# Transformer layer: conditioned norm, two attentions, product-key retrieval, expert mixture

A Trainium2 kernel in raw Bass, and a series of changes to it. Each change is traced through the code, then its result is given.

The kernel runs one layer in phases, each a block in which the engines follow their own streams and meet only through counted semaphores. Outside `build_ada`, weight tiles pass through `WeightStream`: the sync queue fills four `raw` slots, the pool engine splits each tile into `hi` and `lo`, and the PE multiplies three products of the split weights and activations into PSUM. The attention phases form scores, exponentials, transposed probabilities and value products across the eight entries of `c.bank`, with the PE, scalar and vector engines handing each bank on by semaphore. After retrieval, `build_gates` builds the gate matrix from one-hot products slot by slot, and `build_experts` streams the expert tiles and gates each hidden chunk. Semaphores such as `used`, `product` and `kept` get an initial increment equal to the buffer depth, so the first waits pass.

## The inputs

The reference program's inputs, by name, type and shape:

~~~text
x_prompt: float32 [1, 512, 2048]
x_sample: float32 [8, 16, 2048]
c_prompt: float32 [1, 2048]
c_sample: float32 [8, 2048]
cache_fox_k: float32 [1, 8, 1024, 8, 128]
cache_fox_v: float32 [1, 8, 1024, 8, 128]
cache_fox_logf: float32 [1, 8, 1024, 8]
cache_band_k: float32 [1, 8, 512, 8, 128]
cache_band_v: float32 [1, 8, 512, 8, 128]
w_ada: float32 [1, 2048, 12288]
b_ada: float32 [1, 12288]
norm_mix: float32 [1, 2048]
norm_ffn: float32 [1, 2048]
w_in: float32 [1, 2048, 10248]
b_forget: float32 [1, 8]
rel_bias: float32 [1, 8, 257]
w_branch_fox: float32 [1, 1024, 2048]
w_branch_band: float32 [1, 1024, 2048]
w_out: float32 [1, 2048, 2048]
w_query: float32 [1, 2048, 2048]
sub_keys: float32 [1, 8, 2, 128, 128]
expert_u: float32 [1, 16384, 2048]
expert_v: float32 [1, 16384, 2048]
norm_final: float32 [2048]
~~~

## The kernel

This version passes the check below. Parts that the changes do not touch are left out, as marked.

~~~python
from contextlib import ExitStack
import numpy as np
import concourse.bass as bass
from concourse import mybir
F32 = mybir.dt.float32
F32R = mybir.dt.float32r
U32 = mybir.dt.uint32
ALU = mybir.AluOpType
ACT = mybir.ActivationFunctionType
AX = mybir.AxisListType
P = 128
D = 2048
DC = D // P
TP = 512
NB, TS = 8, 16
T = TP + NB * TS
TT = T // P
HALF = T // 2
KT = 8
NC9 = 1 + NB
H = 8
HD = 128
PAST = 1024
BW = 512
REL = 128
NREL = 2 * REL + 1
RPAD = 400
QK_SCALE = HD ** -0.5
EPS = 1e-6
NEG = -1e30
LOWEST = -3e38
NKEY = 128
TOPK = 16
GROUP = 8
NGROUP = NKEY // GROUP
GB = 32
NGB = T // GB
RAW, SPLIT = 4, 2
class Chip:
    def __init__(self, nc, ctx):
# ... lines 41 to 43 left out
        self.passed = nc.alloc_semaphore(name="passed")
# ... lines 45 to 55 left out
        self.scores = ctx.enter_context(nc.psum_tensor("scores", [P, 3 * 512], F32))
        rest = ctx.enter_context(nc.psum_tensor("rest", [P, 5 * 512], F32))
        self.bank = [self.scores[:, b * 512:(b + 1) * 512] for b in range(3)]
        self.bank += [rest[:, b * 512:(b + 1) * 512] for b in range(5)]
    def sb(self, name, shape, dt, ctx=None):
        return (ctx or self.ctx).enter_context(self.nc.sbuf_tensor(name, shape, dt))
    def sem(self, name):
        handle = self.nc.alloc_semaphore(name=name)
        self.phase_sems.append(handle)
        return handle
# ... lines 66 to 104 left out
def build_ada(c, w_ada, b_ada, cond):
    nc = c.nc
    NW = 6 * D // 512
    KQ = DC // RAW
    FB = 512 // P
# ... lines 110 to 121 left out
            def _(sp):
                sp.dma_start(cond_in[:], cond).then_inc(small_in, 16)
                sp.dma_start(bias[:], b_ada).then_inc(small_in, 16)
                def load(i, first):
                    for s in range(2 * RAW):
                        if not first:
                            sp.wait_ge(tile_used, i * (2 * RAW) + (s + 1 - 2 * RAW))
                        sp.dma_start(ring[:, s], w_ada[i * (2 * RAW) + s]).then_inc(loaded[s], 16)
                first_then_loop(sp, NW * RAW // (2 * RAW), load)
            @block.scalar
            def _(act):
                act.wait_ge(small_in, 32)
                act.activation(cond_act[:], cond_in[:], ACT.Silu).then_inc(cond_ready, 1)
# ... lines 135 to 182 left out
def build_norm(c, name, x_dram, gain, scale_row, shift_row, out_dram=None):
    nc = c.nc
    with ExitStack() as tmp:
# ... lines 186 to 197 left out
        with nc.Block() as block:
            @block.sync
            def _(sp):
                sp.dma_start(gains[:], gain).then_inc(sem["gain_in"], 16)
                if x_dram is not None:
                    for q in range(4):
                        sp.dma_start(c.acc[:, 4 * q:4 * q + 4, :],
                                     x_dram[4 * q:4 * q + 4].rearrange("k p t -> p k t")).then_inc(x_in[q], 16)
                if out_dram is not None:
                    with sp.Fori(0, DC // 2) as i:
                        for b in range(2):
                            sp.wait_ge(sem["normed"], i * 2 + (b + 1))
                            sp.dma_start(out_dram[i * 2 + b], value[:, b, :]).then_inc(stored[b], 16)
                    for b in range(2):
                        sp.wait_ge(stored[b], 16 * (DC // 2))
# ... lines 213 to 236 left out
            def _(pe):
                for k in range(DC):
                    pe.wait_ge(sem["squared"], k + 1)
                    for h in range(2):
                        mm = pe.matmul(sums[h], c.ones[:], square[:, k % 2, h * HALF:(h + 1) * HALF],
                                       start=(k == 0), stop=(k == DC - 1))
                    mm.then_inc(sem["summed"], 1)
            @block.vector
            def _(dve):
# ... lines 246 to 268 left out
                with dve.Fori(0, DC // 2) as i:
                    for b in range(2):
# ... lines 271 to 273 left out
                        dve.wait_ge(sem["lo"], k + 1)
                        dve.tensor_tensor(normed[:, b, :], c.acc[:, k, :], rstd[:], ALU.mult).then_inc(sem["normed"], 1)
                        dve.wait_ge(sem["normed"], k + 1)
                        dve.tensor_tensor(val, row, mult[:, k, 1:NC9].unsqueeze(2).broadcast_to([P, NB, TS]),
                                          ALU.mult).then_inc(sem["sample_a"], 1)
                        dve.wait_ge(sem["sample_a"], k + 1)
                        dve.tensor_tensor(val, val, c.ada[:, k + shift_row * DC, 1:NC9].unsqueeze(2).broadcast_to([P, NB, TS]),
                                          ALU.add).then_inc(sem["sample"], 1)
                        dve.wait_ge(sem["sample"], k + 1)
                        dve.wait_ge(sem["hi"], k + 1)
                        dve.tensor_tensor(c.act_lo[:, k, :], value[:, b, :], c.act_hi[:, k, :].bitcast(F32),
                                          ALU.subtract).then_inc(sem["lo"], 1)
class WeightStream:
    def __init__(self, c, tmp, name):
# ... lines 288 to 295 left out
    def load_four(self, sp, tiles, n):
        for s in range(RAW):
            sp.wait_ge(self.split, n + (s + 1))
            sp.dma_start(self.raw[:, s], tiles[n + s]).then_inc(self.loaded[s], 16)
    def load(self, sp, tiles, count):
        with sp.Fori(0, count // RAW) as i:
            self.load_four(sp, tiles, i * RAW)
    def divide(self, pool, count):
        pool.sem_inc(self.split, RAW)
        pool.sem_inc(self.used, SPLIT)
        with pool.Fori(0, count // RAW) as i:
            for s in range(RAW):
                n = i * RAW + s
                pool.wait_ge(self.loaded[s], i * 16 + 16)
                pool.wait_ge(self.used, n + 1)
                own_instruction(self.c, pool)
                pool.tensor_copy(self.hi[s % SPLIT][:], self.raw[:, s]).then_inc(self.rounded, 1)
                pool.wait_ge(self.rounded, n + 1)
                pool.tensor_tensor(self.lo[s % SPLIT][:], self.raw[:, s],
                                   self.hi[s % SPLIT][:].bitcast(F32), ALU.subtract).then_inc(self.split, 1)
    def multiply(self, pe, n, slot, out, x_hi, x_lo, k0, start, stop, chunk_ready=None):
        pe.wait_ge(self.split, n + (1 + RAW))
        for k in range(KT):
            if chunk_ready is not None:
                pe.wait_ge(chunk_ready, k0 + k + 1)
            hi, lo = (w[slot][:, k * P:(k + 1) * P] for w in (self.hi, self.lo))
            for j, (w, x) in enumerate(((hi, x_hi), (hi, x_lo), (lo, x_hi))):
                for h in range(2):
                    mm = pe.matmul(out[h], w, x[:, k0 + k, h * HALF:(h + 1) * HALF],
                                   start=(start and k == 0 and j == 0), stop=(stop and k == KT - 1 and j == 2))
        mm.then_inc(self.used, 1)
def build_projection(c, w_heads, w_forget, b_forget, proj, logf):
    nc = c.nc
    NM = 6 * H
# ... lines 330 to 344 left out
            def _(sp):
                sp.dma_start(fw[:], w_forget).then_inc(small_in, 16)
                sp.dma_start(fb[:], b_forget).then_inc(small_in, 16)
                ws.load(sp, w_heads, 2 * NM)
                sp.wait_ge(fstep, 5)
                sp.dma_start(logf.rearrange("(t p) h -> p t h", p=P), lg[:]).then_inc(fstored, 16)
                sp.wait_ge(fstored, 16)
            @block.gpsimd
            def _(pool):
                ws.divide(pool, 2 * NM)
            @block.tensor
            def _(pe):
                pe.wait_ge(fw_ready, 1)
                for t in range(TT):
                    for k in range(DC):
                        xh, xl = (x[:, k, t * P:(t + 1) * P] for x in (c.act_hi, c.act_lo))
                        for j, (x, w) in enumerate(((xh, fw_hi), (xh, fw_lo), (xl, fw_hi))):
                            mm = pe.matmul(c.bank[4][:, t * H:(t + 1) * H], x, w[:, k, :],
                                           start=(k == 0 and j == 0), stop=(k == DC - 1 and j == 2))
                mm.then_inc(forget, 1)
                with pe.Fori(0, NM // 2) as i:
                    for b in range(2):
                        m = i * 2 + b
                        pe.wait_ge(half0, m + 1)
                        pe.wait_ge(half1, m + 1)
                        for kh in range(2):
                            ws.multiply(pe, m * 2 + kh, kh, out[b], c.act_hi, c.act_lo, kh * KT, kh == 0, kh == 1)
# ... lines 372 to 415 left out
def build_forget_sums(c, logf, cache_logf, negf_p, negf_s):
    nc = c.nc
    NK = PAST // P
# ... lines 419 to 429 left out
            def _(pool):
                pool.memset(triangle[:], -1.0).then_inc(filled, 1)
                pool.wait_ge(filled, 1)
                pool.affine_select(out=triangle[:], in_=triangle[:], compare_op=ALU.is_ge, fill=0.0, base=0,
                                   pattern=[[1, P + PAST]], channel_multiplier=-1).then_inc(made, 1)
            @block.sync
            def _(sp):
                sp.dma_start(lp[:], logf[0:TP].rearrange("(t p) h -> p t h", p=P)).then_inc(small_in, 16)
                sp.dma_start(ls[:], cache_logf).then_inc(small_in, 16)
                sp.dma_start(ln[:], logf[TP:T].rearrange("(b i) h -> i b h", i=TS)).then_inc(small_in, 16)
                sp.wait_ge(copied, 2)
                sp.dma_start(negf_p, out_p[:]).then_inc(stored, 16)
                sp.dma_start(negf_s, out_s[:]).then_inc(stored, 16)
                sp.wait_ge(stored, 32)
# ... lines 444 to 462 left out
            def _(dve):
                dve.wait_ge(summed, 1)
                dve.tensor_copy(out_p[:], c.bank[3][0:H, :]).then_inc(copied, 1)
                dve.wait_ge(summed, 2)
                for b in range(2):
                    dve.tensor_copy(out_s[:, b * 512:(b + 1) * 512], c.bank[b][0:NB * H, :])
                dve.tensor_copy(out_s[:, PAST:PAST + TS], c.bank[2][0:NB * H, 0:TS]).then_inc(copied, 1)
def build_prompt_attention(c, name, proj, base, yt, negf_p=None, rel=None):
    nc = c.nc
    NQ = TP // P
    with ExitStack() as tmp:
# ... lines 474 to 489 left out
        with nc.Block() as block:
            @block.sync
            def _(sp):
                if rel is None:
                    sp.dma_start(bias[:], negf_p.rearrange("h t -> (h t)").unsqueeze(0)).then_inc(sem["bias_in"], 16)
                else:
                    row = rel.shape[1]
                    sp.dma_start(bias[:], bass.AP(tensor=rel.tensor, offset=rel.offset + RPAD - (TP - P - REL) - (P - 1),
                                                  ap=[[1, P], [row, H], [1, TP]])).then_inc(sem["bias_in"], 16)
                def load(i, first):
                    for b in range(2):
                        if not first:
                            sp.wait_ge(sem["turned"], (i * 2 + (b - 2)) * NQ + NQ)
                        for j in range(3):
                            sp.dma_start(qkv[:, b, j], proj[i * 2 + (base + j * H + b), :, 0:TP]).then_inc(loaded[b], 16)
                first_then_loop(sp, H // 2, load)
            if rel is not None:
                @block.gpsimd
                def _(pool):
                    pool.wait_ge(sem["bias_in"], 16)
                    pool.memset(bias[P // 2:P, :, TP - P // 2:TP], NEG).then_inc(sem["bias_ready"], 1)
            @block.tensor
            def _(pe):
                if rel is None:
                    pe.wait_ge(sem["bias_in"], 16)
                else:
                    pe.wait_ge(sem["bias_ready"], 1)
                def head(i, first):
                    for b in range(2):
                        h = i * 2 + b
                        pe.wait_ge(loaded[b], i * 48 + 48)
                        pe.wait_ge(sem["q"], h + 1)
                        for t in range(NQ):
                            n = (t + 1) * P
                            if not (first and b == 0):
                                pe.wait_ge(sem["exped"], (h - 1) * NQ + (t + 1))
                            out = c.bank[t][:, 0:n]
                            if rel is None:
                                pe.matmul(c.bank[t][:, t * P:n], c.ident[:], c.causal[:], start=True, stop=False,
                                          skip_group_check=True)
                            pe.matmul(out, q[:, b, t * P:(t + 1) * P], qkv[:, b, 1, 0:n], start=(rel is not None), stop=False,
# ... lines 531 to 539 left out
                        for k in range(NQ):
                            mm = pe.transpose(c.bank[4][:, k * P:(k + 1) * P], qkv[:, b, 2, k * P:(k + 1) * P], c.ident[:])
                        mm.then_inc(sem["v_turned"], 1)
                        for t in range(NQ):
                            r = h * NQ + t
                            pe.wait_ge(sem["prob"], r + 1)
                            if not (first and b == 0 and t < 2):
                                pe.wait_ge(sem["prob_t"], r - 1)
                            for k in range(t + 1):
                                mm = pe.transpose(c.bank[5 + t % 2][:, k * P:(k + 1) * P], prob[:, t, k * P:(k + 1) * P], c.ident[:])
                            mm.then_inc(sem["turned"], 1)
                def values(h, used):
                    pe.wait_ge(sem["prob_t"], h * NQ + NQ)
                    pe.wait_ge(sem["v"], h + 1)
                    if used:
                        pe.wait_ge(sem["y"], h)
                    for k in reversed(range(NQ)):
                        mm = pe.matmul(c.bank[7][:, k * P:TP], v[:, k, :], prob_t[:, k, k * P:TP],
                                       start=(k == NQ - 1), stop=(k == 0), skip_group_check=True)
                    mm.then_inc(sem["y_product"], 1)
# ... lines 560 to 614 left out
            def _(pool):
                with pool.Fori(0, H // 2) as i:
                    for b in range(2):
                        pool.wait_ge(sem["y"], i * 2 + (b + 1))
                        pool.dma_start(yt[i * 2 + b, :, 0:TP], y[:, b]).then_inc(stored[b], 16)
                for b in range(2):
                    pool.wait_ge(stored[b], 16 * (H // 2))
def build_sample_attention(c, name, proj, base, yt, past, k_cache, v_cache, negf_s=None, rel=None):
    nc = c.nc
    L = past + TS
    NK = past // P
    NT = H * past // 2048
    HT = H // NT
    KV = NK // NT
    NBK = past // 512
    with ExitStack() as tmp:
# ... lines 631 to 654 left out
        with nc.Block() as block:
# ... lines 656 to 683 left out
            @block.gpsimd
            def _(pool):
                pool.memset(q_pad[:], 0.0).then_inc(sem["zeroed"], 1)
            @block.tensor
            def _(pe):
                if rel is not None:
                    pe.wait_ge(sem["bias_in"], 16 * H)
                def sequence(b, first):
                    pe.wait_ge(sem["picked"], b * 3 + 3)
                    for s in range(NT):
                        pe.wait_ge(k_in[s], b * 16 + 16)
                        for hh in range(HT):
                            h = s * HT + hh
                            for j in range(NBK):
                                mm = pe.matmul(s_bank(j)[:], q_flat[:, h * P:(h + 1) * P],
                                               k_ring[:, s, hh, j * 512:(j + 1) * 512], start=(h == 0), stop=False,
                                               skip_group_check=True)
                            pe.matmul(s_bank(NBK)[:, 0:TS], q_flat[:, h * P:(h + 1) * P], k_new[:, h, :],
                                      start=(h == 0), stop=False, skip_group_check=True)
# ... lines 703 to 705 left out
                    rows = c.head_rows[:].rearrange("k h i -> k (h i)") if rel is None else c.flip[:]
                    for j in range(NBK):
                        pe.matmul(s_bank(j)[:], rows, bias[:, j * 512:(j + 1) * 512], start=False, stop=True, skip_group_check=True)
                    mm = pe.matmul(s_bank(NBK)[:, 0:TS], rows, bias[:, past:L], start=False, stop=(rel is not None),
                                   skip_group_check=True)
                    if rel is None:
                        mm = pe.matmul(s_bank(NBK)[:, 0:TS], c.query_rows[:].rearrange("k h i -> k (h i)"),
                                       c.causal[0:TS, 0:TS], start=False, stop=True, skip_group_check=True)
                    mm.then_inc(sem["scores"], 1)
                    if not first:
                        pe.wait_ge(sem["prob_t"], b * (NBK + 1))
                    for h in range(H):
                        mm = pe.transpose(c.bank[3 + h // 4][0:TS, (h % 4) * HD:(h % 4 + 1) * HD], v_new[:, h, :], c.ident[:])
                    mm.then_inc(sem["v_turned"], 1)
                    if not first:
                        values(b - 1, b - 1)
                    pe.wait_ge(sem["prob"], b + 1)
                    pe.wait_ge(sem["v_rows"], b + 1)
                    for k in range(NK):
                        mm = pe.transpose(c.bank[3 + k // 4][:, (k % 4) * P:(k % 4 + 1) * P], prob[:, k * P:(k + 1) * P], c.ident[:])
                        if k % 4 == 3:
                            mm.then_inc(sem["turned"], 1)
                    pe.transpose(c.bank[5][0:TS, 0:P], prob[:, past:L], c.ident[:]).then_inc(sem["turned"], 1)
                    if not first:
                        turn_back(b - 1)
                def values(b, kept):
                    if not (isinstance(kept, int) and kept == 0):
                        pe.wait_ge(sem["y"], kept)
                    for n, k in enumerate([NK, *range(NK)]):
                        if k < NK and k % KV == 0:
                            pe.wait_ge(v_in[k // KV], b * 16 + 16)
                        for h in range(H):
                            out = c.bank[6 + h // 4][0:TS, (h % 4) * HD:(h % 4 + 1) * HD]
                            if k < NK:
                                lhs, rhs = prob_t[:, k, h * TS:(h + 1) * TS], v_ring[:, k // KV, k % KV, h * HD:(h + 1) * HD]
                            else:
                                lhs, rhs = prob_t[0:TS, k, h * TS:(h + 1) * TS], v_rows[:, h * HD:(h + 1) * HD]
                            mm = pe.matmul(out, lhs, rhs, start=(n == 0 and h % 4 == 0), stop=(n == NK), skip_group_check=True)
                        if k == NK:
                            mm.then_inc(sem["v_rows_used"], 1)
                        elif k % KV == KV - 1:
                            mm.then_inc(sem["v_used"], 1)
                def turn_back(b):
                    pe.wait_ge(sem["o_rows"], b + 1)
                    own_instruction(c, pe)
                    for h in range(H):
                        mm = pe.transpose(c.bank[6][:, h * TS:(h + 1) * TS], o_rows[:, h * HD:(h + 1) * HD],
                                          c.ident[0:TS, 0:TS])
                    mm.then_inc(sem["o_turned"], 1)
                sequence(0, True)
                sequence(1, False)
                with pe.Fori(2, NB) as b:
                    sequence(b, False)
                pe.wait_ge(sem["prob_t"], NB * (NBK + 1))
                values(NB - 1, NB - 1)
                turn_back(NB - 1)
            @block.scalar
            def _(act):
                def sequence(b, first):
                    act.wait_ge(sem["maxed"], b + 1)
                    if not first:
                        act.wait_ge(sem["turned"], b * (NBK + 1))
                    act.activation(prob[:], c.scores[:, 0:L], ACT.Exp, bias=stat[:, 0:1],
                                   accum_out=stat[:, 1:2]).then_inc(sem["exped"], 1)
                    act.wait_ge(sem["v_turned"], b + 1)
                    if not first:
                        act.wait_ge(sem["v_rows_used"], b)
                    act.activation(v_rows[:, 0:512], c.bank[3][0:TS, :], ACT.Copy)
                    act.activation(v_rows[:, 512:1024], c.bank[4][0:TS, :], ACT.Copy).then_inc(sem["v_rows"], 1)
                    for j in range(NBK):
                        act.wait_ge(sem["turned"], b * (NBK + 1) + (j + 1))
                        act.activation(prob_t[:, 4 * j:4 * j + 4, :].rearrange("p k q -> p (k q)"), c.bank[3 + j][:],
                                       ACT.Copy).then_inc(sem["prob_t"], 1)
                    act.wait_ge(sem["turned"], b * (NBK + 1) + (NBK + 1))
                    act.activation(prob_t[0:TS, NK, :], c.bank[5][0:TS, 0:P], ACT.Copy).then_inc(sem["prob_t"], 1)
                first_then_loop(act, NB, sequence)
            @block.vector
            def _(dve):
                dve.wait_ge(sem["new_in"], 48)
                dve.wait_ge(sem["zeroed"], 1)
                def pick(b, first):
                    if not first:
                        dve.wait_ge(sem["v_turned"], b)
                    at = bass.ds(b * TS, TS)
                    dve.tensor_scalar(q_pad[:, :, 0:TS], new[:, 0, :, at], QK_SCALE, None, ALU.mult).then_inc(sem["picked"], 1)
                    dve.tensor_copy(k_new[:], new[:, 1, :, at]).then_inc(sem["picked"], 1)
                    dve.tensor_copy(v_new[:], new[:, 2, :, at]).then_inc(sem["picked"], 1)
                def softmax(b):
                    dve.wait_ge(sem["scores"], b + 1)
# ... lines 795 to 797 left out
                    dve.wait_ge(sem["recip"], b + 1)
                    dve.tensor_scalar(prob[:], prob[:], stat[:, 2:3], None, ALU.mult).then_inc(sem["prob"], 1)
                def rows_of(b):
                    dve.wait_ge(sem["v_used"], b * NT + NT)
                    dve.tensor_copy(o_rows[:, 0:512], c.bank[6][0:TS, :])
                    dve.tensor_copy(o_rows[:, 512:1024], c.bank[7][0:TS, :]).then_inc(sem["o_rows"], 1)
                def keep(b):
                    dve.wait_ge(sem["o_turned"], b + 1)
                    dve.tensor_copy(y[:, :, bass.ds(b * TS, TS)],
                                    c.bank[6][:, 0:H * TS].rearrange("p (h i) -> p h i", i=TS)).then_inc(sem["y"], 1)
                pick(0, True)
                softmax(0)
                pick(1, False)
                softmax(1)
                rows_of(0)
                with dve.Fori(2, NB) as b:
                    pick(b, False)
                    keep(b - 2)
                    softmax(b)
# ... lines 817 to 820 left out
class Residual:
# ... lines 822 to 825 left out
    def add(self, dve, n, m, out):
# ... lines 827 to 830 left out
        dve.tensor_tensor(self.sample[:], tail, gate(1, NC9).unsqueeze(2).broadcast_to([P, NB, TS]),
                          ALU.mult).then_inc(self.scaled, 1)
        dve.scalar_tensor_tensor(out=c.acc[:, m, 0:HALF], in0=out[0], scalar=gate(0, 1),
                                 in1=c.acc[:, m, 0:HALF], op0=ALU.mult, op1=ALU.add)
# ... lines 835 to 849 left out
            def _(sp):
                ws.load(sp, tiles, 3 * DC)
            @block.gpsimd
            def _(pool):
                ws.divide(pool, 3 * DC)
# ... lines 855 to 876 left out
            def _(pe):
                def columns(i, first):
                    for b in range(2):
                        m = i * 2 + b
                        pe.wait_ge(merged, m + 1)
                        for j in range(3):
                            n = m * 3 + j
                            if j == 2:
                                ws.multiply(pe, n, (3 * b + j) % 2, c.halves(4 * b), y_hi, y_lo, 0, True, True,
                                            chunk_ready=lo if first and b == 0 else None)
                            else:
                                ws.multiply(pe, n, (3 * b + j) % 2, c.halves(4 * b + 2), c.act_hi, c.act_lo,
                                            j * KT, j == 0, j == 1)
                first_then_loop(pe, DC // 2, columns)
# ... lines 891 to 920 left out
            def _(sp):
                ws.load(sp, tiles, 2 * DC)
            @block.gpsimd
            def _(pool):
                ws.divide(pool, 2 * DC)
            @block.scalar
            def _(act):
                for k in range(DC):
                    act.activation(c.act_hi[:, k], c.acc[:, k], ACT.Copy).then_inc(hi, 1)
                act.wait_ge(lo, DC)
                act.dma_start(c.acc[:], x_dram.rearrange("k p t -> p k t")).then_inc(x_in, 16)
            @block.tensor
            def _(pe):
                def columns(i, first):
                    for b in range(2):
                        m = i * 2 + b
                        pe.wait_ge(res.added, m + 1)
                        for kh in range(2):
                            ws.multiply(pe, m * 2 + kh, kh, c.halves(2 * b), c.act_hi, c.act_lo, kh * KT, kh == 0,
                                        kh == 1, chunk_ready=lo if first and b == 0 else None)
                first_then_loop(pe, DC // 2, columns)
            @block.vector
            def _(dve):
                dve.sem_inc(res.added, 2)
                for k in range(DC):
                    dve.wait_ge(hi, k + 1)
                    dve.tensor_tensor(c.act_lo[:, k], c.acc[:, k], c.act_hi[:, k].bitcast(F32),
                                      ALU.subtract).then_inc(lo, 1)
                dve.wait_ge(x_in, 16)
                with dve.Fori(0, DC // 2) as i:
                    for b in range(2):
                        m = i * 2 + b
                        dve.wait_ge(ws.used, m * 2 + (2 + SPLIT))
                        res.add(dve, m, m, c.halves(2 * b))
def build_retrieval(c, tiles, sub_keys, key1_t, key2_t, gate_t):
    nc = c.nc
    NHD = H // 2
    with ExitStack() as tmp:
# ... lines 959 to 980 left out
        STEPS = 21
        with nc.Block() as block:
            @block.sync
            def _(sp):
                sp.dma_start(keys[:], sub_keys).then_inc(keys_in, 16)
                ws.load(sp, tiles, 2 * DC)
            @block.gpsimd
            def _(pool):
                ws.divide(pool, 2 * DC)
# ... lines 990 to 1050 left out
            def _(dve):
# ... lines 1052 to 1055 left out
                def head(h, hb):
# ... lines 1057 to 1111 left out
                    for s in range(2):
# ... lines 1113 to 1116 left out
                        dve.tensor_tensor(cand[:], cand[:], top_atf[:, :, s, :].unsqueeze(2).broadcast_to([P, TT, TOPK, TOPK]),
                                          ALU.mult).then_inc(step, 1)
                        done(14 + 3 * s)
                        dve.tensor_reduce(found[s][:, :, bass.ds(h * TOPK, TOPK)], cand[:], AX.X, ALU.add).then_inc(step, 1)
                        done(15 + 3 * s)
                    dve.wait_ge(expd, h + 1)
# ... lines 1123 to 1126 left out
                    dve.tensor_tensor(found[2][:, :, bass.ds(h * TOPK, TOPK)], shifted[:],
                                      total[:, 1].unsqueeze(2).broadcast_to([P, TT, TOPK]), ALU.mult).then_inc(step, 1)
                    done(21)
                first_then_loop(dve, NHD, retrieve)
                for j, out in enumerate((key1_t, key2_t, gate_t)):
                    dve.wait_ge(turned, j + 1)
                    dve.tensor_copy(out[:, 0:512], c.bank[2 * j][:])
                    op = dve.tensor_copy(out[:, 512:T], c.bank[2 * j + 1][:, 0:T - 512])
                op.then_inc(gate_ready, 1)
                dve.wait_ge(gate_ready, 1)
def build_gates(c, key1_t, key2_t, gate_t, gates):
    nc = c.nc
    Q = 4
    NQ = GB // Q
    SLOTS = 2
    with ExitStack() as tmp:
        gate_hi, gate_lo = (c.sb(f"gate_{n}", [P, T], F32R, tmp) for n in ("hi", "lo"))
        rounded = c.sem("gates_rounded")
        gbuf = c.sb("gate_batch", [P, 2, NKEY, GB], F32, tmp)
        onehot = [c.sb(f"onehot{s}", [P, Q, NKEY], F32R, tmp) for s in range(SLOTS)]
        second = [c.sb(f"onehot_second{s}", [P, Q, NKEY], F32, tmp) for s in range(SLOTS)]
        wide_hi = [c.sb(f"gated_hi{s}", [P, Q, NKEY], F32R, tmp) for s in range(SLOTS)]
        wide_lo = [c.sb(f"gated_lo{s}", [P, Q, NKEY], F32R, tmp) for s in range(SLOTS)]
        sel, both, gated, product, kept = (c.sem(f"gates_{n}") for n in ("sel", "both", "gated", "product", "kept"))
        stored = [c.sem(f"gates_stored{b}") for b in range(2)]
        with nc.Block() as block:
            @block.gpsimd
            def _(pool):
                with pool.Fori(0, T // Q // SLOTS) as i:
                    for s in range(SLOTS):
                        n = i * SLOTS + s
                        pool.wait_ge(sel, n + 1)
                        pool.tensor_tensor(wide_hi[s][:], second[s][:],
                                           gate_hi[:, bass.ds(n * Q, Q)].bitcast(F32).unsqueeze(2).broadcast_to([P, Q, NKEY]),
                                           ALU.mult).then_inc(gated, 1)
            @block.vector
            def _(dve):
                dve.tensor_copy(gate_hi[:], gate_t[:]).then_inc(rounded, 1)
                dve.wait_ge(rounded, 1)
                dve.tensor_tensor(gate_lo[:], gate_t[:], gate_hi[:].bitcast(F32), ALU.subtract).then_inc(rounded, 1)
                dve.wait_ge(rounded, 2)
                dve.sem_inc(product, SLOTS)
                with dve.Fori(0, T // Q // SLOTS) as i:
                    for s in range(SLOTS):
                        n = i * SLOTS + s
                        of = lambda v: v[:, bass.ds(n * Q, Q)].unsqueeze(2).broadcast_to([P, Q, NKEY])
                        every = c.iota[:].unsqueeze(1).broadcast_to([P, Q, NKEY])
                        dve.wait_ge(product, n + 1)
                        dve.tensor_tensor(second[s][:], every, of(key2_t), ALU.is_equal).then_inc(sel, 1)
                        dve.tensor_tensor(onehot[s][:], every, of(key1_t), ALU.is_equal)
                        dve.wait_ge(sel, n + 1)
                        dve.tensor_tensor(wide_lo[s][:], second[s][:], of(gate_lo[:].bitcast(F32)), ALU.mult).then_inc(both, 1)
            @block.tensor
            def _(pe):
                with pe.Fori(0, T // Q // SLOTS) as i:
                    for s in range(SLOTS):
                        n = i * SLOTS + s
                        pe.wait_ge(both, n + 1)
                        pe.wait_ge(gated, n + 1)
                        pe.wait_ge(kept, n + 1)
                        for j in range(Q):
                            out = c.bank[s][:, j * NKEY:(j + 1) * NKEY]
                            pe.matmul(out, onehot[s][:, j, :], wide_hi[s][:, j, :], start=True, stop=False)
                            mm = pe.matmul(out, onehot[s][:, j, :], wide_lo[s][:, j, :], start=False, stop=True)
                        mm.then_inc(product, 1)
            @block.scalar
            def _(act):
                def batches(i, first):
                    for b in range(2):
                        if not first:
                            act.wait_ge(stored[b], i * 16)
                        with act.Fori(0, NQ // SLOTS) as q:
                            for s in range(SLOTS):
                                n = (i * 2 + b) * NQ + (q * SLOTS + s)
                                act.wait_ge(product, n + (1 + SLOTS))
                                act.activation(gbuf[:, b, :, bass.ds((q * SLOTS + s) * Q, Q)].rearrange("p c t -> p t c"),
                                               c.bank[s][:].rearrange("p (t c) -> p t c", c=NKEY), ACT.Copy).then_inc(kept, 1)
                act.sem_inc(kept, SLOTS)
                first_then_loop(act, NGB // 2, batches)
            @block.sync
            def _(sp):
                with sp.Fori(0, NGB // 2) as i:
                    for b in range(2):
                        sp.wait_ge(kept, (i * 2 + b) * NQ + (NQ + SLOTS))
                        sp.dma_start(gates[i * 2 + b], gbuf[:, b]).then_inc(stored[b], 16)
                for b in range(2):
                    sp.wait_ge(stored[b], 16 * (NGB // 2))
def build_experts(c, tiles, gates):
    nc = c.nc
    NU = 2 * GROUP
    NV = DC
    with ExitStack() as tmp:
# ... lines 1219 to 1222 left out
        gate = c.sb("gate_chunk", [P, 2, T], F32, tmp)
        hidden = c.sb("hidden", [P, T], F32, tmp)
        gate_in = [c.sem(f"expert_gate_in{b}") for b in range(2)]
        gelu, gated, hi, lo = (c.sem(f"expert_{n}") for n in ("gelu", "gated", "hi", "lo"))
        with nc.Block() as block:
            @block.sync
            def _(sp):
                with sp.Fori(0, NGROUP) as g:
                    with sp.Fori(0, NU // RAW) as i:
                        ws.load_four(sp, tiles, g * (NU + NV) + i * RAW)
                    with sp.Fori(0, NV // RAW) as i:
                        ws.load_four(sp, tiles, g * (NU + NV) + (i * RAW + NU))
            @block.gpsimd
            def _(pool):
                ws.divide(pool, NGROUP * (NU + NV))
            @block.tensor
            def _(pe):
                with pe.Fori(0, NGROUP) as g:
                    with pe.Fori(0, GROUP // 2) as i:
                        for b in range(2):
                            j = i * 2 + b
                            pe.wait_ge(gelu, (g * GROUP + j) * 2 + 2)
                            for kh in range(2):
                                ws.multiply(pe, g * (NU + NV) + j * 2 + kh, kh, c.halves(2 * b), c.act_hi, c.act_lo,
                                            kh * KT, kh == 0, kh == 1)
                    pe.wait_ge(lo, g * GROUP + (GROUP + 1))
                    own_instruction(c, pe)
                    with pe.Fori(0, NV // 2) as i:
                        for b in range(2):
                            m = i * 2 + b
                            pe.wait_ge(res.added, g * NV + m + 1)
                            ws.multiply(pe, g * (NU + NV) + (m + NU), b, c.halves(4 + 2 * b), w_hi, w_lo, 0, True, True)
            @block.scalar
            def _(act):
                act.sem_inc(gelu, 4)
                with act.Fori(0, NGROUP) as g:
                    with act.Fori(0, GROUP // 2) as i:
                        for b in range(2):
                            j = i * 2 + b
                            n = g * GROUP + j
                            act.wait_ge(gated, n + 1)
                            act.dma_start(gate[:, b].rearrange("p (q t) -> p q t", t=GB),
                                          gates[:, :, n, :].rearrange("q p t -> p q t")).then_inc(gate_in[b], 16)
                            act.wait_ge(ws.used, g * (NU + NV) + j * 2 + (2 + SPLIT))
                            act.wait_ge(lo, n + 1)
                            for h in range(2):
                                act.activation(hidden[:, h * HALF:(h + 1) * HALF], c.halves(2 * b)[h],
                                               ACT.Gelu).then_inc(gelu, 1)
                            act.wait_ge(gated, n + 3)
                            act.activation(w_hi[:, j], hidden[:], ACT.Copy).then_inc(hi, 1)
            @block.vector
            def _(dve):
                dve.sem_inc(gated, 2)
                dve.sem_inc(lo, 1)
                dve.sem_inc(res.added, 2)
                with dve.Fori(0, NGROUP) as g:
                    with dve.Fori(0, GROUP // 2) as i:
                        for b in range(2):
                            j = i * 2 + b
                            n = g * GROUP + j
                            dve.wait_ge(gelu, n * 2 + (2 + 4))
                            dve.wait_ge(gate_in[b], (g * (GROUP // 2) + i) * 16 + 16)
                            dve.tensor_tensor(hidden[:], hidden[:], gate[:, b], ALU.mult).then_inc(gated, 1)
                            dve.wait_ge(hi, n + 1)
                            dve.tensor_tensor(w_lo[:, j], hidden[:], w_hi[:, j].bitcast(F32), ALU.subtract).then_inc(lo, 1)
                    with dve.Fori(0, NV // 2) as i:
                        for b in range(2):
                            m = i * 2 + b
                            dve.wait_ge(ws.used, g * (NU + NV) + m + (NU + 1 + SPLIT))
                            res.add(dve, g * NV + m, m, c.halves(4 + 2 * b))
def tiles_of(w):
# ... lines 1294 to 1297 left out
def lay_out(a):
# ... lines 1299 to 1307 left out
    return {
# ... lines 1309 to 1321 left out
        "fox_v": np.ascontiguousarray(a["cache_fox_v"][0].reshape(NB, 4, 2, P, H * HD).transpose(
            0, 1, 3, 2, 4)).reshape(NB * 4, P, 2048),
        "band_k": np.ascontiguousarray(a["cache_band_k"][0].reshape(NB, BW, 2, 4, HD).transpose(
            0, 2, 4, 3, 1)).reshape(NB * 2, P, 2048),
        "band_v": np.ascontiguousarray(a["cache_band_v"][0].reshape(NB, 2, 2, P, H * HD).transpose(
            0, 1, 3, 2, 4)).reshape(NB * 2, P, 2048),
        "rel": np.pad(a["rel_bias"][0][:, ::-1], ((0, 0), (RPAD, 0)), mode="edge"),
        "w_forget": np.ascontiguousarray(w_in[:, f0:f1].reshape(DC, P, H).transpose(1, 0, 2)),
        "b_forget": np.ascontiguousarray(np.broadcast_to(a["b_forget"][0], (P, H))),
        "w_merge": np.stack([np.concatenate([gates[r], branches[r]], axis=1) for r in range(2)]).reshape(
            2 * DC * 3, P, KT * P),
        "w_out": tiles_of(a["w_out"][0]),
        "w_query": tiles_of(a["w_query"][0]),
        "sub_keys": np.ascontiguousarray(a["sub_keys"][0].reshape(2 * H, NKEY, P).transpose(2, 0, 1)),
        "experts": np.concatenate([
            a["expert_u"][0].reshape(P, NGROUP, GROUP, 2, KT, P).transpose(1, 2, 3, 5, 4, 0).reshape(
                NGROUP, 2 * GROUP, P, KT * P),
            a["expert_v"][0].reshape(P, NGROUP, GROUP, DC, P).transpose(1, 3, 0, 2, 4).reshape(
                NGROUP, DC, P, KT * P)], axis=1).reshape(-1, P, KT * P),
    }
def build(nc, inp, proj, logf, y_out):
    negf_p = nc.dram_tensor("negf_prompt", [H, TP], F32, kind="Internal").ap()
    negf_s = nc.dram_tensor("negf_sample", [NB * H, PAST + TS], F32, kind="Internal").ap()
    yt = nc.dram_tensor("mixer_out", [2, H, P, T], F32, kind="Internal").ap()
    gates = nc.dram_tensor("gate_matrix", [NGB, P, NKEY, GB], F32, kind="Internal").ap()
# ... lines 1347 to 1386 left out
def kernel(**inputs):
# ... lines 1388 to 1391 left out
    inp = {n[3:]: nc.dram_tensor(n, v.shape, mybir.dt.from_np(v.dtype), kind="ExternalInput").ap()
           for n, v in arrays.items()}
    proj = nc.dram_tensor("out_proj", [6 * H, P, T], F32, kind="ExternalOutput").ap()
    logf = nc.dram_tensor("out_logf", [T, H], F32, kind="ExternalOutput").ap()
    y_out = nc.dram_tensor("out_y", [DC, P, T], F32, kind="ExternalOutput").ap()
# ... lines 1397 to 1407 left out
~~~

## The check

Each version is built for the chip and then run in the instruction-level simulator with its race detector on. The run must end, and the outputs must be finite and agree with the reference within bounds. A version can fail by a data race (a PSUM bank conflict among them), a semaphore race, a deadlock, NaN or inf, wrong values, a read of memory that it has not written, or a refusal by the build. The simulator fills memory that was never written with NaN and refuses most reads of bytes that still belong to an earlier tile.

## Change 1, to the kernel above

~~~diff
--- before.py
+++ after.py
@@ -690,6 +690,9 @@
                     pe.wait_ge(sem["bias_in"], 16 * H)
                 def sequence(b, first):
                     pe.wait_ge(sem["picked"], b * 3 + 3)
+                    for h in range(H):
+                        mm = pe.transpose(c.bank[3 + h // 4][0:TS, (h % 4) * HD:(h % 4 + 1) * HD], v_new[:, h, :], c.ident[:])
+                    mm.then_inc(sem["v_turned"], 1)
                     for s in range(NT):
                         pe.wait_ge(k_in[s], b * 16 + 16)
                         for hh in range(HT):
@@ -712,13 +715,6 @@
                         mm = pe.matmul(s_bank(NBK)[:, 0:TS], c.query_rows[:].rearrange("k h i -> k (h i)"),
                                        c.causal[0:TS, 0:TS], start=False, stop=True, skip_group_check=True)
                     mm.then_inc(sem["scores"], 1)
-                    if not first:
-                        pe.wait_ge(sem["prob_t"], b * (NBK + 1))
-                    for h in range(H):
-                        mm = pe.transpose(c.bank[3 + h // 4][0:TS, (h % 4) * HD:(h % 4 + 1) * HD], v_new[:, h, :], c.ident[:])
-                    mm.then_inc(sem["v_turned"], 1)
-                    if not first:
-                        values(b - 1, b - 1)
                     pe.wait_ge(sem["prob"], b + 1)
                     pe.wait_ge(sem["v_rows"], b + 1)
                     for k in range(NK):
~~~

The change moves the transposes of `v_new` into `bank[3]` and `bank[4]` to the start of `sequence`, and drops both the `sem["prob_t"]` wait before them and the in-sequence call of `values`. Two things are to be checked: whether `act` has finished copying `bank[3]` and `bank[4]` into `prob_t` when those transposes write, and whether `sem["v_used"]` and `sem["v_rows_used"]` reach the counts that `rows_of` and `act` await.

In `sequence(b)` the PE now waits for `sem["picked"]` at `b * 3 + 3` and at once transposes `v_new` into `c.bank[3]` and `c.bank[4]`. Late in `sequence(0)` it transposes `prob` into those banks and raises `sem["turned"]`; at count 1 `act` copies `c.bank[3][:]` into `prob_t`. `sequence(1)` needs `picked` 6, raised by `pick(1)`, which waits for `sem["v_turned"]` 1 and follows `softmax(0)`. `softmax(0)` raises the `prob` count that those transposes await, so it cannot depend on the later copy. Nothing makes the PE wait for that copy: it writes partitions 0-15 of bank 3 while `act` may be reading them. The Trainium skill's page "PSUM — Partial Sum Buffer" calls two engines in one bank and quadrant a collision, so this is a data race.

The counts hold a second fault. `values` now runs only after the loop. `act` waits for `v_rows_used` 1, the PE for `v_rows` 2, `rows_of(0)` for `v_used` 4 (`NT` is 4 for `past` 1024), and none arrives. Those waits lie behind the first `prob_t` copies, so the race is met first.

Verdict: it fails with a data race.

Result: the version failed with a data race.

~~~text
PsumBankConflict: PSUM bank conflict (core 0): Activation READ(rest) and the earlier PE WRITE(rest) both use PSUM bank 3, partitions 0-31, and nothing orders them: the earlier instruction is PE instruction #5882 and engine Activation is only synchronized with PE instructions through #5873. Two engines may not access one 2048-byte PSUM bank within the same 32-partition quadrant at the same time, reads included and whether or not their bytes overlap (here partitions 0-15 on PE and 0-127 on Activation): the bank is one single-ported RAM per partition and the hardware does not arbitrate. On trn2 the NEFF runs to completion and NRT reports TRAINIUM_NC_ERROR_TYPE_PSUM_COLLISION (NRT_EXEC_COMPLETED_WITH_ERR, code 1004), a colliding read can return corrupted data and a colliding Activation or DVE write is mostly dropped; measured for every pairing of a PE write, an Activation read or write and a DVE read or write in one block, clean across quadrants and across banks. Order the two with a semaphore wait, or put them on different banks. (neuron-cc's scheduler fences such pairs, in a pass concourse does not run; Tile serializes the accesses to each PSUM bank.)
[cut]
~~~

## Change 2, to the kernel above

~~~diff
--- before.py
+++ after.py
@@ -718,7 +718,7 @@
                         mm = pe.transpose(c.bank[3 + h // 4][0:TS, (h % 4) * HD:(h % 4 + 1) * HD], v_new[:, h, :], c.ident[:])
                     mm.then_inc(sem["v_turned"], 1)
                     if not first:
-                        values(b - 1, b - 1)
+                        values(b - 1)
                     pe.wait_ge(sem["prob"], b + 1)
                     pe.wait_ge(sem["v_rows"], b + 1)
                     for k in range(NK):
@@ -728,9 +728,7 @@
                     pe.transpose(c.bank[5][0:TS, 0:P], prob[:, past:L], c.ident[:]).then_inc(sem["turned"], 1)
                     if not first:
                         turn_back(b - 1)
-                def values(b, kept):
-                    if not (isinstance(kept, int) and kept == 0):
-                        pe.wait_ge(sem["y"], kept)
+                def values(b):
                     for n, k in enumerate([NK, *range(NK)]):
                         if k < NK and k % KV == 0:
                             pe.wait_ge(v_in[k // KV], b * 16 + 16)
@@ -749,15 +747,12 @@
                     pe.wait_ge(sem["o_rows"], b + 1)
                     own_instruction(c, pe)
                     for h in range(H):
-                        mm = pe.transpose(c.bank[6][:, h * TS:(h + 1) * TS], o_rows[:, h * HD:(h + 1) * HD],
+                        mm = pe.transpose(c.bank[5][:, P + h * TS:P + (h + 1) * TS], o_rows[:, h * HD:(h + 1) * HD],
                                           c.ident[0:TS, 0:TS])
                     mm.then_inc(sem["o_turned"], 1)
-                sequence(0, True)
-                sequence(1, False)
-                with pe.Fori(2, NB) as b:
-                    sequence(b, False)
+                first_then_loop(pe, NB, sequence)
                 pe.wait_ge(sem["prob_t"], NB * (NBK + 1))
-                values(NB - 1, NB - 1)
+                values(NB - 1)
                 turn_back(NB - 1)
             @block.scalar
             def _(act):
@@ -804,7 +799,7 @@
                 def keep(b):
                     dve.wait_ge(sem["o_turned"], b + 1)
                     dve.tensor_copy(y[:, :, bass.ds(b * TS, TS)],
-                                    c.bank[6][:, 0:H * TS].rearrange("p (h i) -> p h i", i=TS)).then_inc(sem["y"], 1)
+                                    c.bank[5][:, P:P + H * TS].rearrange("p (h i) -> p h i", i=TS)).then_inc(sem["y"], 1)
                 pick(0, True)
                 softmax(0)
                 pick(1, False)
~~~

The change moves the output of `turn_back` and the read in `keep` to `bank[5]`, drops the `sem["y"]` wait from `values`, and runs `sequence` through `first_then_loop`. Two things are to be checked: whether `rows_of` has read `bank[6]` and `bank[7]` before the next `values` writes them, and whether writes to `bank[5]` by `turn_back` are ordered against its reads by `act` and `keep`.

`rows_of(b - 1)` copies bank 6, then bank 7, and the second copy raises `sem["o_rows"]` to `b`; the vector engine's queue is strict FIFO. In `sequence(b)`, `turn_back(b - 1)` waits for that count, and `values(b)` comes later, in `sequence(b + 1)` or after the loop. Banks 6 and 7 have therefore been read before they are overwritten, and `keep` no longer reads bank 6, so the dropped `sem["y"]` wait is not needed there.

In `sequence(b)` the PE transposes the tail of `prob` into `c.bank[5][0:TS, 0:P]` and raises `sem["turned"]`; `act` then copies those partitions into `prob_t`. The PE goes straight to `turn_back(b - 1)`, whose only wait is `sem["o_rows"]`. That count depends on `values(b - 1)` and `rows_of(b - 1)`, not on the `prob_t` copies of `sequence(b)`; the PE awaits those only in `sequence(b + 1)` or, for the last `b`, after the loop.

So for `b` from 1 `turn_back` writes columns 128 to 255 of bank 5 on all partitions while `act` may be reading partitions 0-15. Separate columns do not help, because a collision covers the bank within a quadrant. `keep` lacks the same order against `act`, but it waits for `sem["o_turned"]`, so the write races first.

Verdict: it fails with a data race.

Result: the version failed with a data race.

~~~text
PsumBankConflict: PSUM bank conflict (core 0): PE WRITE(rest) and the earlier Activation READ(rest) both use PSUM bank 5, partitions 0-31, and nothing orders them: the earlier instruction is Activation instruction #304 and engine PE is only synchronized with Activation instructions through #301. Two engines may not access one 2048-byte PSUM bank within the same 32-partition quadrant at the same time, reads included and whether or not their bytes overlap (here partitions 0-15 on Activation and 0-127 on PE): the bank is one single-ported RAM per partition and the hardware does not arbitrate. On trn2 the NEFF runs to completion and NRT reports TRAINIUM_NC_ERROR_TYPE_PSUM_COLLISION (NRT_EXEC_COMPLETED_WITH_ERR, code 1004), a colliding read can return corrupted data and a colliding Activation or DVE write is mostly dropped; measured for every pairing of a PE write, an Activation read or write and a DVE read or write in one block, clean across quadrants and across banks. Order the two with a semaphore wait, or put them on different banks. (neuron-cc's scheduler fences such pairs, in a pass concourse does not run; Tile serializes the accesses to each PSUM bank.)
[cut]
~~~

## Change 3, to the kernel above

~~~diff
--- before.py
+++ after.py
@@ -1138,17 +1138,23 @@
     nc = c.nc
     Q = 4
     NQ = GB // Q
-    SLOTS = 2
+    SLOTS = 4
+    AHEAD = 2
     with ExitStack() as tmp:
         gate_hi, gate_lo = (c.sb(f"gate_{n}", [P, T], F32R, tmp) for n in ("hi", "lo"))
         rounded = c.sem("gates_rounded")
         gbuf = c.sb("gate_batch", [P, 2, NKEY, GB], F32, tmp)
+        second = [c.sb(f"onehot_second{s}", [P, Q, NKEY], F32, tmp) for s in range(SLOTS)]
         onehot = [c.sb(f"onehot{s}", [P, Q, NKEY], F32R, tmp) for s in range(SLOTS)]
-        second = [c.sb(f"onehot_second{s}", [P, Q, NKEY], F32, tmp) for s in range(SLOTS)]
         wide_hi = [c.sb(f"gated_hi{s}", [P, Q, NKEY], F32R, tmp) for s in range(SLOTS)]
         wide_lo = [c.sb(f"gated_lo{s}", [P, Q, NKEY], F32R, tmp) for s in range(SLOTS)]
-        sel, both, gated, product, kept = (c.sem(f"gates_{n}") for n in ("sel", "both", "gated", "product", "kept"))
+        sel, gated, low, both, product, kept = (
+            c.sem(f"gates_{n}") for n in ("sel", "gated", "low", "both", "product", "kept"))
         stored = [c.sem(f"gates_stored{b}") for b in range(2)]
+        def act_share(s):
+            return Q if s % 2 == 0 else Q // 2
+        def of(v, n, lo=0, hi=Q):
+            return v[:, bass.ds(n * Q + lo, hi - lo)].unsqueeze(2).broadcast_to([P, hi - lo, NKEY])
         with nc.Block() as block:
             @block.gpsimd
             def _(pool):
@@ -1156,8 +1162,7 @@
                     for s in range(SLOTS):
                         n = i * SLOTS + s
                         pool.wait_ge(sel, n + 1)
-                        pool.tensor_tensor(wide_hi[s][:], second[s][:],
-                                           gate_hi[:, bass.ds(n * Q, Q)].bitcast(F32).unsqueeze(2).broadcast_to([P, Q, NKEY]),
+                        pool.tensor_tensor(wide_hi[s][:], second[s][:], of(gate_hi[:].bitcast(F32), n),
                                            ALU.mult).then_inc(gated, 1)
             @block.vector
             def _(dve):
~~~

The change raises `SLOTS` in `build_gates` from 2 to 4, reorders two allocations, adds `AHEAD`, `low`, `act_share` and a shared `of`, and uses that `of` on the pool engine. Two things are to be checked: whether the added slot buffers fit in SBUF beside everything still allocated, and whether the `product` and `kept` counts protect each slot and its `c.bank[s]` at the new depth.

A slot holds four buffers of `Q * NKEY` = 512 four-byte elements, 2 KiB each, so four slots take 32 KiB per partition. With `gbuf` at 32 KiB and `gate_hi` and `gate_lo` at 5 KiB the phase needs 69 KiB, or 76.5 KiB with `key1_t`, `key2_t` and `gate_t`. `build_experts` holds more beside the same `c` buffers: 40 KiB for `w_hi` and `w_lo`, 32 KiB of weight stream, 7.5 KiB for `gate` and `hidden`. The slots fit.

`dve.sem_inc(product, SLOTS)` now starts `product` at 4, so the wait for `n + 1` means that product `n - 4`, the slot's previous user, is done. The pool engine follows through `sel`. `kept` also starts at 4, so the PE's wait for `n + 1` means copy `n - 4` has left `c.bank[s]`. `act` waits for `n + 5`, its own product.

`T // Q // SLOTS` is 40 trips, 160 steps, equal to `NGB` 20 times `NQ` 8; `NQ // SLOTS` is 2, so `n` modulo 4 is `s` on every engine. The pool engine's `of` gives the same four columns, and the vector engine's lambda shadows it only locally. `low`, `AHEAD` and `act_share` are unused.

Verdict: it passes the check.

Result: the version passed the check.
